# A change to a kernel

A Trainium2 kernel in raw Bass. Each change is traced through the code before it is run; then its result is given, and at the end why.

## The inputs

From the reference program:

~~~python
D_MODEL = 1024
BATCH = 1
SEQ = 1024
DEPTH = 1
N_MEM = 256
D_MIX = D_MODEL
CHUNK = 128
GM_GROUPS = 4
GM_WIDTH = D_MIX // 2
GM_DIM = GM_WIDTH // GM_GROUPS
SB_WIDTH = D_MIX - GM_WIDTH
SB_HEADS = 8
SB_HEAD_DIM = SB_WIDTH // SB_HEADS
Q_BLOCK = 128
IN_COLS = 2 * GM_WIDTH + 3 * SB_WIDTH
X_HEADS = 4
X_HEAD_DIM = D_MODEL // X_HEADS
D_FF = 4 * D_MODEL
EPS = 1e-6
kernel_name = "hybrid_gmlp_stickbreaking_memxattn_block"
_drawn_inputs = setup_inputs
def setup_inputs(seed: int = 0) -> dict:
    key = jax.random.key(seed)
    ks = jax.random.split(key, 20)
    f32 = jnp.float32
    def nrm(k, shape, scale):
        return jax.random.normal(k, shape, f32) * scale
    def gain(k, shape):
        return 1.0 + 0.02 * jax.random.normal(k, shape, f32)
    L = DEPTH
    return {
        "x": jax.random.normal(ks[0], (BATCH, SEQ, D_MODEL), f32),
        "mem": jax.random.normal(ks[1], (BATCH, N_MEM, D_MODEL), f32),
        "norm_mix_g": gain(ks[2], (L, D_MODEL)),
        "w_in": nrm(ks[3], (L, D_MODEL, IN_COLS), D_MODEL ** -0.5),
        "gm_v_norm_g": gain(ks[4], (L, GM_WIDTH)),
        "w_spatial": nrm(ks[5], (L, GM_GROUPS, CHUNK, CHUNK), 0.5 * CHUNK ** -0.5),
        "b_spatial": 1.0 + 0.01 * jax.random.normal(ks[6], (L, GM_GROUPS, CHUNK), f32),
        "head_norm_g": gain(ks[7], (L, D_MIX)),
        "w_out": nrm(ks[8], (L, D_MIX, D_MODEL), D_MIX ** -0.5),
        "norm_cross_g": gain(ks[9], (L, D_MODEL)),
        "norm_mem_g": gain(ks[10], (L, D_MODEL)),
        "w_cq": nrm(ks[11], (L, D_MODEL, D_MODEL), D_MODEL ** -0.5),
        "w_ckv": nrm(ks[12], (L, D_MODEL, 2 * D_MODEL), D_MODEL ** -0.5),
        "w_co": nrm(ks[13], (L, D_MODEL, D_MODEL), D_MODEL ** -0.5),
        "norm_ffn_g": gain(ks[14], (L, D_MODEL)),
        "w_ff1": nrm(ks[15], (L, D_MODEL, D_FF), D_MODEL ** -0.5),
        "w_ff2": nrm(ks[16], (L, D_FF, D_MODEL), D_FF ** -0.5),
        "norm_final_g": gain(ks[17], (D_MODEL,)),
    }
def setup_inputs(seed=0):
    import zlib
    import numpy as np
    out = dict(_drawn_inputs(seed))
    spreads = {}
    factors = {'norm_mix_g': 3.179,
     'gm_v_norm_g': 8.0,
     'b_spatial': 8.0,
     'head_norm_g': 3.79,
     'norm_cross_g': 8.0,
     'norm_mem_g': 8.0,
     'norm_ffn_g': 3.796,
     'norm_final_g': 2.864}
    for name, (base, spread) in spreads.items():
        noise = np.random.default_rng([zlib.crc32(name.encode()), seed]).standard_normal(out[name].shape)
        drawn = base * np.exp(spread * noise) if base else spread * noise
        out[name] = __import__('jax').numpy.asarray(drawn.astype(out[name].dtype))
    for name, factor in factors.items():
        out[name] = (out[name] * factor).astype(out[name].dtype)
    return out
~~~

## The kernel

This version passes the check below. Parts that the changes do not touch are left out, as marked.

~~~python
import concourse.bass as bass
from concourse import mybir
from concourse.alu_op_type import AluOpType as ALU
import numpy as np
F32 = mybir.dt.float32
F32R = mybir.dt.float32r
ACT = mybir.ActivationFunctionType
AX = mybir.AxisListType
P = 128
D = 1024
SEQ = 1024
TB = SEQ // P
KC = D // P
HALF = 512
GROUPS = 4
HEADS = 8
HD = 64
PAIRS = HEADS // 2
# ... lines 19 to 29 left out
N_V = 0
N_QK = N_V + 8
N_GV = N_QK + 4 * PAIRS
N_U = N_GV + 8
N_OUT = N_U + 8
N_CQ = N_OUT + 16
N_CK = N_CQ + 16
N_CV = N_CK + 16
N_CO = N_CV + 16
N_FF = N_CO + 16
# ... lines 40 to 46 stand in the diff
    def counted(m):
        if N_QK <= m < N_GV or N_CQ <= m < N_CV or m >= N_FF:
            return m % 2 == 0
        return m % 8 < 7
    return sum(counted(m) for m in range(n + 1))
# ... lines 52 to 57 stand in the diff
    base = (nc.sbuf_base + 31) // 32 * 32
    A0 = base
    B0 = A0 + 64 * KB
    H0 = B0 + 64 * KB
    WS0 = H0 + 32 * KB
    RAW0 = WS0 + 32 * KB
    MISC0 = RAW0 + 8 * KB
    misc_at = [MISC0]
    def at(name, shape, dtype, offset):
        return nc.alloc_sbuf_tensor_at(name, shape, dtype, offset=offset)
    def misc(name, shape, dtype=F32):
        t = at(name, shape, dtype, misc_at[0])
        misc_at[0] += (4 * int(np.prod(shape[1:])) + 31) // 32 * 32
        return t
    AT_ = at("actA", [P, 2, KC, SEQ], F32R, A0)
    BT_ = at("actB", [P, 2, KC, SEQ], F32R, B0)
    XSA = at("stageA", [P, KC, SEQ], F32, A0 + 32 * KB)
# ... lines 75 to 80 stand in the diff
    M_W = [896, 1024]
    BE_W = [640, 768, 896, 1024]
    MBUF = at("one_minus_beta", [P, sum(M_W)], F32, B0 + 48 * KB)
    NEGM = at("causal_neg", [P, P], F32, B0 + 48 * KB + 4 * sum(M_W))
    A_T_EVEN = misc_at[0]
    ATR = [misc("a_T_even", [P, 2, 7 * P], F32R), at("a_T_odd", [P, 2, SEQ], F32R, B0 + 56 * KB)]
# ... lines 87 to 98 stand in the diff
    MEMT = BT_[:, :, :, 0:N_MEM]
    K2T = BT_[:, :, :, N_MEM:2 * N_MEM]
    BF = at("actB_f32", [P, 2, KC, SEQ], F32, B0)
    def v2_at(part, mb, c):
        return BT_[:, part, 2 * mb + c, HALF:SEQ]
    def pt_at(v, part, mb):
        return BT_[:, part, 4 + 2 * (v % 2) + mb, HALF:SEQ]
    HID = at("hid_T", [P, 2, 4, SEQ], F32R, A0)
# ... lines 107 to 113 left out
    CG = misc("gains", [P, 5, KC])
# ... lines 115 to 118 left out
    G_MIX, G_HEAD, G_CROSS, G_MEM, G_FFN = range(5)
    PS = nc.alloc_psum_tensor("ps", [P, 8, HALF], F32)
    def f32(ap):
        return ap.bitcast(F32)
    S = {}
    def sem(name):
        S[name] = nc.alloc_semaphore(name)
        return S[name]
    raw_in = [sem(f"raw_in{i}") for i in range(RAW_SLOTS)]
    w_hi = sem("w_hi")
    w_lo_pool = sem("w_lo_pool")
    w_lo_dve = sem("w_lo_dve")
    w_used = sem("w_used")
    const_in = sem("const_in")
    const_made = sem("const_made")
    x_in = [sem(f"x_in{t}") for t in range(TB)]
    class Norm:
        def __init__(self, name):
            self.squared = sem(name + "_squared")
            self.mean = sem(name + "_mean")
            self.rstd = sem(name + "_rstd")
            self.scaled = sem(name + "_scaled")
            self.turned = sem(name + "_turned")
            self.hi = sem(name + "_hi")
            self.lo = sem(name + "_lo")
    n_x, n_h1, n_mem, n_h2, n_fin = (Norm(n) for n in ("x", "h1", "mem", "h2", "fin"))
    v_done, v_hi, v_lo = sem("v_done"), sem("v_hi"), sem("v_lo")
    proj_done, qk_hi, qk_lo, qk_now = sem("proj_done"), sem("qk_hi"), sem("qk_lo"), sem("qk_now_ready")
    z_done, z_masked, sig, scanned, a_done = sem("z_done"), sem("z_masked"), sem("sig"), sem("scanned"), sem("a_done")
# ... lines 148 to 154 stand in the diff
    a_squared, a_summed, a_mean, a_rstd, a_scaled = (sem("a_" + n) for n in ("squared", "summed", "mean", "rstd", "scaled"))
    mt_turned, mt_hi, mt_lo = sem("mt_turned"), sem("mt_hi"), sem("mt_lo")
    x2_in = [sem(f"x_again{t}") for t in range(TB)]
    wout_done, wout_added = sem("wout_done"), sem("wout_added")
    q2_done, q2_hi, q2_lo = sem("q2_done"), sem("q2_hi"), sem("q2_lo")
    mem_in = sem("mem_in")
    k2_done, k2_hi, k2_lo = sem("k2_done"), sem("k2_hi"), sem("k2_lo")
    v2_done, v2_hi, v2_lo = sem("v2_done"), sem("v2_hi"), sem("v2_lo")
    xs_done, xs_max, xs_neg, xs_exp, xs_inv, xs_prob = (sem("xs_" + n) for n in ("done", "max", "neg", "exp", "inv", "prob"))
    xt_done, xt_hi, xt_lo, xo_done, xo_hi, xo_lo = (sem(n) for n in ("xt_done", "xt_hi", "xt_lo", "xo_done", "xo_hi", "xo_lo"))
    down_done, down_added = sem("down_done"), sem("down_added")
    ff1_done, ff_relu, ff_sq, hid_hi, hid_lo = (sem(n) for n in ("ff1_done", "ff_relu", "ff_sq", "hid_hi", "hid_lo"))
    gf_in, y_made, y_out = sem("gf_in"), sem("y_made"), sem("y_out")
    def wait_lo(eng, n, more=0):
        eng.wait_ge(w_lo_dve if lo_on_vector(n) else w_lo_pool, lo_count(n) + more)
    def tok(tb, n=1):
        return slice(tb * P, (tb + n) * P)
    def xs(stage, tb):
        return stage[:, :, tok(tb)]
    def split_hi(out, src, gain=None):
        if gain is None:
            return nc.scalar.activation(out, src, ACT.Copy)
        return nc.scalar.activation(out, src, ACT.Copy, scale=gain)
    def split_lo(out, src, hi, gain=None):
        if gain is None:
            return nc.vector.tensor_tensor(out, src, f32(hi), ALU.subtract)
        return nc.vector.scalar_tensor_tensor(out, src, gain, f32(hi), ALU.mult, ALU.subtract)
    def freed(n):
        if n < N_QK:
            return (w_used, used_count(n)) if n < 7 else (v_done, TB)
        if n < N_GV:
            pair, j = divmod(n - N_QK, 4)
            return (w_used, used_count(n)) if j % 2 == 0 else (proj_done, 4 * pair + j + 1)
        for first, done in ((N_GV, gv_done), (N_U, u_done), (N_OUT, wout_done), (N_OUT + 8, wout_done), (N_CO, down_done), (N_CO + 8, down_done)):
# ... lines 189 to 200 left out
        return (w_used, used_count(n)) if kh == 0 else (ff1_done, 4 + f + 1)
    def place_free(n):
        if n < WS_SLOTS:
            return None
        if n < N_QK + 4:
            return freed(n - 8)
# ... lines 207 to 224 stand in the diff
    def unit_of(w, kh, c):
        return w.rearrange("(k p) n -> p k n", p=P)[:, 4 * kh:4 * kh + 4, bass.ds(c, P)]
    block = nc.Block()
    with block:
        @block.sync
        def _(sp):
            def load(n, src, more=0, unit=False):
# ... lines 232 to 236 left out
                sp.dma_start(dst, src).then_inc(raw_in[n % 4], 16)
# ... lines 238 to 278 left out
        def _(pool):
# ... lines 280 to 287 left out
            def row_rstd(norm, tb, width=D, src=SS, dst=RS):
# ... lines 289 to 291 left out
                pool.tensor_tensor(dst[:, tb:tb + 1], dst[:, tb:tb + 1], NEGH[:, 0:1], ALU.pow).then_inc(norm.rstd, 1)
# ... lines 293 to 299 left out
            for j in range(4):
                weight_lo(pool, N_QK + j)
            def weigh(u, s):
                tb = s % TB
                w = (tb + 1) * P
# ... lines 305 to 323 stand in the diff
            def group_rstd(which, tb, n, width, summed, mean, rstd):
                pool.wait_ge(summed, tb + 1)
                s, r = ST[:, 0, which, tb, 0:n], ST[:, 1, which, tb, 0:n]
# ... lines 327 to 335 stand in the diff
                if tb == TB - 1:
                    for n in range(N_CQ, N_CQ + 2):
                        weight_lo(pool, n)
                row_rstd(n_h1, tb)
            for n in range(N_CQ + 2, N_CQ + 8):
                weight_lo(pool, n)
# ... lines 342 to 372 left out
        def _(act):
# ... lines 374 to 380 left out
            def evac_turned(norm, tb, dst, gain, count0=0):
                for b in range(2):
                    act.wait_ge(norm.turned, 2 * tb + b + 1)
                    for k in range(4 * b, 4 * b + 4):
                        last = split_hi(dst[:, 0, k, tok(tb)], PS[:, 2 + b, tok(k % 4)], CG[:, gain, k:k + 1])
# ... lines 386 to 407 left out
            for j in range(4):
                weight_hi(act, N_QK + j)
            evac_v(TB - 1)
            def evac_proj(j, i4, dst, bank):
                act.wait_ge(proj_done, i4 + j + 1)
# ... lines 413 to 418 stand in the diff
                    n = min(4, tb + 1 - 4 * g) * P
                    count = groups_before(s) + g + 1 + g24
                    act.wait_ge(t_done, count)
                    if g == 0 and not (isinstance(u, int) and u < 2):
                        act.wait_ge(pv_done, u - 1)
                    split_hi(ATR[tb % 2][:, 0, g * HALF:g * HALF + n], PS[:, 4 + g, 0:n]).then_inc(at_hi, 1)
            def sigmoids(u, s):
                tb = s % TB
                w = (tb + 1) * P
                z0 = 2 * (s % 2)
                m0, b0 = sum(M_W[:s % 2]), sum(BE_W[:s % 4])
                zp = PS[:, z0:z0 + 2, :].rearrange("p b n -> p (b n)")[:, 0:w]
                act.wait_ge(z_masked, u + 1)
                nc.scalar.activation(BEBUF[:, b0:b0 + w], zp, ACT.Sigmoid, scale=Z_SCALE).then_inc(sig, 1)
                if not (isinstance(u, int) and u < 2):
                    act.wait_ge(a_done, u - 1)
                nc.scalar.activation(MBUF[:, m0:m0 + w], zp, ACT.Sigmoid, scale=-Z_SCALE).then_inc(sig, 1)
            act.wait_ge(v_lo, TB)
            for u in range(4):
# ... lines 438 to 508 stand in the diff
            def evac_merged(i, tb, half):
                act.wait_ge(mt_turned, i + 1)
                for k in range(4):
                    last = split_hi(AT_[:, 0, 4 * half + k, tok(tb)], PS[:, 2 + i % 2, tok(k)],
                                    CG[:, G_HEAD, 4 * half + k:4 * half + k + 1])
# ... lines 514 to 528 stand in the diff
                square_a(tb)
            gelu_u(5)
            evac_merged(4, 4, 1)
            evac_merged(5, 0, 0)
            gelu_u(6)
# ... lines 534 to 692 left out
        def _(dve):
# ... lines 694 to 716 left out
            def lo_proj(j, i4, dst, bank):
                dve.wait_ge(qk_hi, i4 + j + 1)
                half = slice((j % 2) * HALF, (j % 2 + 1) * HALF)
                split_lo(dst[:, j // 2, 1, half], PS[:, bank, :], dst[:, j // 2, 0, half]).then_inc(qk_lo, 1)
            def take_qk(i, half):
                dve.wait_ge(z_done, 16 * i)
                dve.wait_ge(qk_lo, 4 * i + 4)
                t = slice(half * HALF, (half + 1) * HALF)
                nc.vector.tensor_copy(QKC[:, :, :, t], QKN[:, :, :, t]).then_inc(qk_now, 1)
            for j in range(4):
                lo_proj(j, 0, QKC, 4 + j)
            def scan(u, s):
                w = (s % TB + 1) * P
                m0 = sum(M_W[:s % 2])
                dve.wait_ge(sig, 2 * u + 2)
                m = MBUF[:, m0:m0 + w][:, ::-1]
                nc.vector.tensor_tensor_scan(m, m, m, 1.0, ALU.mult, ALU.bypass).then_inc(scanned, 1)
            def sum_o(u, s, head):
                dve.wait_ge(pv_done, u + 1)
                nc.vector.tensor_reduce(O[:, s % TB, bass.ds(head * HD, HD)], PS[:, 6, 0:2 * HD].rearrange("p (a d) -> p d a", a=2),
                                        AX.X, ALU.add).then_inc(o_done, 1)
            def lo_a(s, g24):
                tb = s % TB
                for g in range(1 if tb < 4 else 2):
                    n = min(4, tb + 1 - 4 * g) * P
                    dve.wait_ge(at_hi, groups_before(s) + g + 1 + g24)
                    keys = slice(g * HALF, g * HALF + n)
                    split_lo(ATR[tb % 2][:, 1, keys], PS[:, 4 + g, 0:n], ATR[tb % 2][:, 0, keys]).then_inc(at_lo, 1)
            def mask(u, s):
                tb = s % TB
                b, c = 2 * (s % 2) + tb // 4, (tb % 4) * P
                dve.wait_ge(z_done, u + 1)
                nc.vector.tensor_tensor(PS[:, b, c:c + P], PS[:, b, c:c + P], NEGM[:, :], ALU.add).then_inc(z_masked, 1)
            dve.wait_ge(const_made, 5)
            for u in range(5):
                if u >= 4:
                    lo_a(u - 4, 0)
# ... lines 754 to 783 stand in the diff
            def group_scale(which, tb, n, rstd, tile, done):
                dve.wait_ge(rstd, tb + 1)
# ... lines 786 to 807 stand in the diff
                    c = 4 * half + k
                    last = split_lo(AT_[:, 1, c, tok(tb)], PS[:, 2 + i % 2, tok(k)], AT_[:, 0, c, tok(tb)], CG[:, G_HEAD, c:c + 1])
                last.then_inc(mt_lo, 1)
            def gate(half, g):
                dve.wait_ge(mix_done, 4 * half + g + 1)
                dve.wait_ge(u_gelu, 4 * half + 4)
                u = U[:, 4 * half:4 * half + 4, tok(g)]
                nc.vector.scalar_tensor_tensor(u, PS[:, 4 + g, :].rearrange("p (c d) -> p c d", c=4), BSP[:, g:g + 1], u,
                                               ALU.add, ALU.mult).then_inc(gated, 1)
            def finish_a(half):
                for tb in range(4 * half, 4 * half + 4):
                    group_sum(a_squared, 2, tb, GROUPS, a_summed)
                    if tb > 4 * half:
# ... lines 821 to 827 stand in the diff
            lo_merged(4, 4, 1)
            lo_merged(5, 0, 0)
            lo_merged(6, 5, 1)
            lo_merged(7, 1, 0)
# ... lines 832 to 974 left out
        def _(pe):
            mm = nc.tensor.matmul
            def three(out, w_hi_, w_lo_, m_hi, m_lo, first, last, between=iter(())):
                mm(out, w_hi_, m_hi, start=first, stop=False)
                next(between, None)
                mm(out, w_hi_, m_lo, start=False, stop=False)
                next(between, None)
                return mm(out, w_lo_, m_hi, start=False, stop=last)
            def turn(chunk, bank, ks):
                for q, k in enumerate(ks):
                    last = nc.tensor.transpose(PS[:, bank, tok(q)], chunk(k), ident[:, :])
                return last
# ... lines 987 to 992 left out
            def token_major(src, tb, bank, n0, done, last_block):
                for k in range(KC):
                    if tb == 0:
                        wait_lo(pe, n0 + k)
                    last = three(PS[:, bank, :], src[:, 0, k, tok(tb)], src[:, 1, k, tok(tb)], WS[:, k, 0, :], WS[:, k, 1, :],
                                 k == 0, k == KC - 1)
                    if last_block and k < KC - 1:
                        last.then_inc(w_used, 1)
                last.then_inc(done, 1)
            def feature_major(src, bank, place, n0, more, cols, done, first_half, last_half):
                for k in range(KC):
# ... lines 1004 to 1007 left out
                    last = three(PS[:, bank, 0:width], w[:, 0, :], w[:, 1, :], src[:, 0, k, cols], src[:, 1, k, cols], k == 0, k == KC - 1)
                    if last_half and k == 3:
                        last.then_inc(w_used, 1)
                last.then_inc(done, 1)
# ... lines 1012 to 1015 left out
            for tb in range(TB):
                pe.wait_ge(n_x.lo, 2 * tb + 2)
                if tb >= 2:
                    pe.wait_ge(v_lo, tb - 1)
# ... lines 1020 to 1027 stand in the diff
                    if j % 2 == 0 and k % 4 == 0:
                        wait_lo(pe, N_QK + place, 4 * pair)
                    w = WS[:, place, :, tok(k % 4)]
                    last = three(PS[:, bank, :], w[:, 0, :], w[:, 1, :], AT_[:, 0, k, halves[j % 2]], AT_[:, 1, k, halves[j % 2]],
                                 k == 0, k == KC - 1, between)
                    if j % 2 == 1 and k == 3:
                        last.then_inc(w_used, 1)
# ... lines 1035 to 1046 stand in the diff
                rows = slice(HD * hh, HD * hh + HD)
                w = (tb + 1) * P
                for b in range(1 if w <= HALF else 2):
                    keys = slice(b * HALF, min(w, (b + 1) * HALF))
                    last = three(PS[:, 2 * (s % 2) + b, 0:keys.stop - keys.start],
                                 QKC[rows, 0, 0, tok(tb)], QKC[rows, 0, 1, tok(tb)], QKC[rows, 1, 0, keys], QKC[rows, 1, 1, keys], True, True, between)
                last.then_inc(z_done, 1)
            def turn_a(u, s, g24, between=iter(())):
# ... lines 1055 to 1057 left out
                for g in range(1 if tb < 4 else 2):
                    if not (isinstance(u, int) and u == 0) and g <= (s - 1) % TB // 4:
                        pe.wait_ge(at_lo, groups_before(s - 1) + g + 1 + g24)
                    for k in range(4 * g, min(4 * g + 4, tb + 1)):
                        next(between, None)
                        last = nc.tensor.transpose(PS[:, 4 + g, tok(k % 4)], BEBUF[:, b0 + k * P:b0 + (k + 1) * P], ident[:, :])
                    last.then_inc(t_done, 1)
            def values(u, s, g24, head):
                tb = s % TB
                if s:
                    pe.wait_ge(o_done, u)
                for sb in range(tb + 1):
                    if sb % 4 == 0:
                        pe.wait_ge(at_lo, groups_before(s) + sb // 4 + 1 + g24)
                    for part in range(2):
                        last = mm(PS[:, 6, 0:2 * HD], ATR[tb % 2][:, part, tok(sb)], VHL[:, sb, head, :],
                                  start=sb == 0 and part == 0, stop=sb == tb and part == 1)
                        if sb == tb and part == 1:
                            last.then_inc(pv_done, 1)
                        yield
            pe.wait_ge(v_lo, TB)
            for u in range(4):
# ... lines 1080 to 1114 stand in the diff
                merged_at[tb, half] = i
                if half == 1:
                    pe.wait_ge(os_scaled, tb + 1)
                else:
                    pe.wait_ge(a_scaled, tb + 1)
                if i >= 2:
                    pe.wait_ge(mt_lo, i - 1)
                else:
# ... lines 1123 to 1140 stand in the diff
                if tb == 4:
                    mix(0)
            mix(1)
            turn_merged(7, 1)
            turn_merged(3, 0)
            pe.wait_ge(u_gelu, TB)
# ... lines 1147 to 1296 left out
~~~

## The check

Each version is built for the chip and then run in the instruction-level simulator with its race detector on. The run must end, and the outputs must be finite and agree with the reference within bounds. A version can fail by a data race, a semaphore race, a deadlock, NaN or inf, wrong values, a read of memory that it has not written, or a refusal by the build. The simulator fills memory that was never written with NaN and refuses most reads of bytes that still belong to an earlier tile.

## Change 1, to the kernel above

~~~diff
--- before.py
+++ after.py
@@ -40,7 +40,7 @@
 RAW_SLOTS = 4
 WS_SLOTS = 8
 def lo_on_vector(n):
-    return N_GV + 4 <= n < N_CQ or N_CO + 8 <= n < N_FF or N_CK + 8 <= n < N_CO and n % 2 == 1
+    return N_U <= n < N_CQ or N_CO + 8 <= n < N_FF or N_CK + 8 <= n < N_CO and n % 2 == 1
 def lo_count(n):
     return sum(lo_on_vector(m) == lo_on_vector(n) for m in range(n + 1))
 def used_count(n):
@@ -52,6 +52,21 @@
 def groups_before(s):
     head, tb = divmod(s, TB)
     return head * 12 + (tb if tb < 4 else 4 + 2 * (tb - 4))
+PARTS = {0: ((1, 3), (1, 4)), 1: ((1, 5), (1, 6)), 2: ((1, 7),),
+         3: ((2, 0), (2, 1)), 4: ((2, 2), (2, 3)), 5: ((2, 4), (2, 5)), 6: ((2, 6), (2, 7)),
+         7: ((3, 0), (3, 1), (3, 2)), 8: ((3, 3), (3, 4), (3, 5)), 9: ((3, 6), (3, 7)),
+         11: ((0, 0), (0, 1)), 12: ((0, 2), (0, 3)), 13: ((0, 4), (0, 5)), 14: ((0, 6), (0, 7)), 15: ((1, 0), (1, 1), (1, 2))}
+EVACUATE = {2: 1, 6: 2, 9: 3, 14: 0}
+V_STEPS = (3, 3, 3, 3, 3, 2, 2, 1)
+V_START = 12
+def v_chunks(pair, t):
+    step = 16 * (pair - (PAIRS - 2)) + t - V_START
+    for tb, n in enumerate(V_STEPS):
+        if 0 <= step < n:
+            each = -(-KC // n)
+            return [(tb, k) for k in range(each * step, min(KC, each * (step + 1)))]
+        step -= n
+    return []
 def build(nc, x, mem, norm_mix_g, w_in, gm_v_norm_g, w_spatial, b_spatial, head_norm_g, w_out,
           norm_cross_g, norm_mem_g, w_cq, w_ckv, w_co, norm_ffn_g, w_ff1, w_ff2, norm_final_g, y):
     KB = 1024
@@ -75,6 +90,7 @@
     XSB = at("stageB", [P, KC, SEQ], F32, B0 + 32 * KB)
     H = at("h", [P, TB, D], F32, H0)
     WS = at("w_split", [P, WS_SLOTS, 2, HALF], F32R, WS0)
+    WGV = at("w_split_gv", [P, 4, 2, HALF], F32R, H0)
     RAW = at("w_raw", [P, RAW_SLOTS, HALF], F32, RAW0)
     VHL = at("v_parts", [P, TB, HEADS, 2 * HD], F32R, B0)
     O = at("attn_out", [P, TB, HALF], F32, B0 + 32 * KB)
@@ -87,12 +103,13 @@
     BEBUF = at("beta", [P, sum(BE_W)], F32, WS0 + 16 * KB)
     QKN = at("qk_next", [P, 2, 2, SEQ], F32R, H0)
     QKC = at("qk_now", [P, 2, 2, SEQ], F32R, H0 + 16 * KB)
-    VN = at("v_norm", [P, 2, TB, HALF], F32R, B0)
+    VN = at("v_norm", [P, TB, 2, HALF], F32R, B0)
+    GV = at("v_gelu", [P, TB, 2, HALF], F32, B0)[:, :, 0, :]
     U = at("u_gated", [P, TB, HALF], F32, B0 + 48 * KB)
     WT = at("w_spatial_T", [P, 2, GROUPS, P], F32R, H0 + 16 * KB)
     WSP = at("w_spatial_masked", [P, GROUPS, P], F32, H0 + 20 * KB)
     GB = at("v_gain", [P, HALF], F32, H0 + 22 * KB)
-    GV = at("gelu_v", [P, 2, HALF], F32, H0 + 24 * KB)
+    SQV = at("squares_v", [P, HALF], F32, H0 + 24 * KB)
     SQ = at("squares", [P, HALF], F32, H0 + 28 * KB)
     ST = at("stats", [P, 2, 3, TB, HEADS], F32, H0 + 30 * KB)
     XM = [at("mem_tile0", [P, KC, P], F32, A0 + 7 * 4 * KB), at("mem_tile1", [P, KC, P], F32, A0 + 32 * KB + 7 * 4 * KB)]
@@ -148,7 +165,7 @@
     t_done, at_hi, at_lo, pv_done, o_done = sem("t_done"), sem("at_hi"), sem("at_lo"), sem("pv_done"), sem("o_done")
     wsp_in, wsp_masked, wt_turned, wt_hi, wt_lo = (sem(n) for n in ("wsp_in", "wsp_masked", "wt_turned", "wt_hi", "wt_lo"))
     gb_in = sem("gb_in")
-    gv_done, gv_gelu, gv_squared, gv_summed, gv_mean, gv_rstd = (sem("gv_" + n) for n in ("done", "gelu", "squared", "summed", "mean", "rstd"))
+    gv_done, gv_copied, gv_gelu, gv_squared, gv_summed, gv_mean, gv_rstd = (sem("gv_" + n) for n in ("done", "copied", "gelu", "squared", "summed", "mean", "rstd"))
     gv_gained, gv_scaled, vn_hi, vn_lo = sem("gv_gained"), sem("gv_scaled"), sem("vn_hi"), sem("vn_lo")
     os_squared, os_summed, os_mean, os_rstd, os_scaled = (sem("o_" + n) for n in ("squared", "summed", "mean", "rstd", "scaled"))
     u_done, u_gelu, mix_done, gated = sem("u_done"), sem("u_gelu"), sem("mix_done"), sem("gated")
@@ -207,18 +224,23 @@
         if n < N_GV + 4:
             return freed(n - 4)
         if n < N_GV + 8:
+            return qk_now, 2 * (PAIRS - 1)
+        if N_U + 4 <= n < N_U + 8:
             return t_done, 24 * PAIRS
         return freed(n - 8)
+    def place_of(n):
+        if N_GV + 4 <= n < N_GV + 8:
+            return WGV[:, n - N_GV - 4]
+        return WS[:, n % 4 if N_QK <= n < N_GV else n % 8]
     def weight_hi(act, n):
         act.wait_ge(raw_in[n % 4], 16 * (n // 4 + 1))
         free = place_free(n)
         if free:
             act.wait_ge(*free)
-        split_hi(WS[:, n % 8 if not N_QK <= n < N_GV else n % 4, 0, :], RAW[:, n % 4, :]).then_inc(w_hi, 1)
+        split_hi(place_of(n)[:, 0, :], RAW[:, n % 4, :]).then_inc(w_hi, 1)
     def weight_lo(eng, n):
         eng.wait_ge(w_hi, n + 1)
-        place = n % 8 if not N_QK <= n < N_GV else n % 4
-        return eng.tensor_tensor(WS[:, place, 1, :], RAW[:, n % 4, :], f32(WS[:, place, 0, :]), ALU.subtract).then_inc(
+        return eng.tensor_tensor(place_of(n)[:, 1, :], RAW[:, n % 4, :], f32(place_of(n)[:, 0, :]), ALU.subtract).then_inc(
             w_lo_dve if lo_on_vector(n) else w_lo_pool, 1)
     def cols_of(w, k, c):
         return w[k * P:(k + 1) * P, c:c + HALF]
@@ -305,19 +327,21 @@
                 m0, b0 = sum(M_W[:s % 2]), sum(BE_W[:s % 4])
                 pool.wait_ge(scanned, u + 1)
                 pool.tensor_tensor(BEBUF[:, b0:b0 + w - 1], BEBUF[:, b0:b0 + w - 1], MBUF[:, m0 + 1:m0 + w], ALU.mult).then_inc(a_done, 1)
+            for j in range(4):
+                weight_lo(pool, N_QK + 4 + j)
             for u in range(1, 4):
                 weigh(u - 1, u - 1)
-            with pool.Fori(0, PAIRS - 1) as i:
+            with pool.Fori(0, PAIRS - 2) as i:
                 for t in range(16):
                     weigh(16 * i + 3 + t, (3 + t) % 16)
-                    if t < 2:
-                        for j in (2 * t, 2 * t + 1):
-                            pool.wait_ge(w_hi, N_QK + 4 + j + 1 + 4 * i)
+                    if t in (5, 12):
+                        for j in ((0, 1) if t == 5 else (2, 3)):
+                            pool.wait_ge(w_hi, N_QK + 8 + j + 1 + 4 * i)
                             pool.tensor_tensor(WS[:, j, 1, :], RAW[:, j, :], f32(WS[:, j, 0, :]), ALU.subtract).then_inc(w_lo_pool, 1)
-            for t in range(12 + 1):
-                weigh(16 * (PAIRS - 1) + 3 + t, (3 + t) % 16)
-                if t < 4:
-                    weight_lo(pool, N_GV + t)
+            for t in range(16 + 12 + 1):
+                weigh(16 * (PAIRS - 2) + 3 + t, (3 + t) % 16)
+                for k in {5: (0, 1), 11: (2, 3), 12: (4, 5), 13: (6, 7)}.get(t, ()):
+                    weight_lo(pool, N_GV + k)
             pool.wait_ge(wsp_in, 16)
             pool.affine_select(out=WSP[:, :, :], in_=WSP[:, :, :], compare_op=ALU.is_ge, fill=0.0, base=0,
                                pattern=[[0, GROUPS], [-1, P]], channel_multiplier=1).then_inc(wsp_masked, 1)
@@ -327,9 +351,15 @@
                 pool.tensor_scalar(r, s, 1.0 / width, EPS, ALU.mult, ALU.add).then_inc(mean, 1)
                 pool.wait_ge(mean, tb + 1)
                 pool.tensor_tensor(r, r, NEGH[:, 0:n], ALU.pow).then_inc(rstd, 1)
+            pool.wait_ge(gb_in, 16)
             for tb in range(TB):
                 group_rstd(1, tb, HEADS, HD, os_summed, os_mean, os_rstd)
                 group_rstd(0, tb, GROUPS, P, gv_summed, gv_mean, gv_rstd)
+                pool.tensor_tensor(GV[:, tb, :], GV[:, tb, :], GB[:, :], ALU.mult).then_inc(gv_gained, 1)
+                pool.wait_ge(os_rstd, tb + 1)
+                o = O[:, tb, :].rearrange("p (g d) -> p g d", g=HEADS)
+                r = ST[:, 1, 1, tb, 0:HEADS].rearrange("p (g a) -> p g a", a=1).to_broadcast([P, HEADS, HD])
+                pool.tensor_tensor(o, o, r, ALU.mult).then_inc(os_scaled, 1)
             for tb in range(TB):
                 group_rstd(2, tb, GROUPS, P, a_summed, a_mean, a_rstd)
             for tb in range(TB):
@@ -413,6 +443,8 @@
                 split_hi(dst[:, j // 2, 0, (j % 2) * HALF:(j % 2 + 1) * HALF], PS[:, bank, :]).then_inc(qk_hi, 1)
             for j in range(4):
                 evac_proj(j, 0, QKC, 4 + j)
+            for j in range(4):
+                weight_hi(act, N_QK + 4 + j)
             def attn_a_hi(u, s, g24):
                 tb = s % TB
                 for g in range(1 if tb < 4 else 2):
@@ -438,71 +470,57 @@
                 if u >= 3:
                     attn_a_hi(u - 3, u - 3, 0)
                 sigmoids(u, u)
-            with act.Fori(0, PAIRS - 1) as i:
+            with act.Fori(0, PAIRS - 2) as i:
                 for t in range(16):
                     s = 1 + t
                     attn_a_hi(16 * i + s, s % 16, 24 * i + 24 * (s // 16))
-                    if t < 2:
-                        for j in (2 * t, 2 * t + 1):
-                            act.wait_ge(raw_in[j], 16 * (N_QK // 4 + 2) + 16 * i)
+                    if t in (4, 11):
+                        for j in ((0, 1) if t == 4 else (2, 3)):
+                            act.wait_ge(raw_in[j], 16 * (N_QK // 4 + 3) + 16 * i)
                             if j % 2 == 0:
-                                act.wait_ge(w_used, used_count(N_QK + j) + 2 * i)
+                                act.wait_ge(w_used, used_count(N_QK + 4 + j) + 2 * i)
                             else:
-                                act.wait_ge(proj_done, 4 * i + j + 1)
+                                act.wait_ge(proj_done, 4 * i + 4 + j + 1)
                             split_hi(WS[:, j, 0, :], RAW[:, j, :]).then_inc(w_hi, 1)
-                    if t in (2, 4, 7, 10):
-                        j = (2, 4, 7, 10).index(t)
-                        evac_proj(j, 4 * i + 4, QKN, 7)
                     sigmoids(16 * i + 4 + t, (4 + t) % 16)
-            for t in range(12 + 3):
-                s = 1 + t
-                last = PAIRS - 1
-                attn_a_hi(16 * last + s, s, 24 * last)
-                if t < 4:
-                    weight_hi(act, N_GV + t)
-                if t < 12:
-                    sigmoids(16 * last + 4 + t, 4 + t)
-            act.wait_ge(z_done, 16 * PAIRS)
-            act.dma_start(WSP[:, :, :], w_spatial.rearrange("g t s -> t g s")).then_inc(wsp_in, 16)
-            act.dma_start(GB[:, :], gm_v_norm_g.rearrange("(a n) -> a n", a=1).to_broadcast([P, HALF])).then_inc(gb_in, 16)
-            for tb in range(4):
-                act.dma_start(H[:, tb, :], x[tok(tb), :]).then_inc(x2_in[tb], 16)
-            for k in range(4, KC):
-                weight_hi(act, N_GV + k)
-            def square_o(tb):
-                act.wait_ge(o_done, 16 * PAIRS)
-                if tb:
-                    act.wait_ge(gv_summed, tb)
-                nc.scalar.activation(SQ[:, :], O[:, tb, :], ACT.Square).then_inc(os_squared, 1)
-            def gelu_v(tb):
-                act.wait_ge(gv_done, tb + 1)
-                if tb >= 2:
-                    act.wait_ge(vn_lo, tb - 1)
-                nc.scalar.activation(GV[:, tb % 2, :], PS[:, tb % 2, :], ACT.Gelu_apprx_tanh).then_inc(gv_gelu, 1)
-            def square_v(tb):
-                act.wait_ge(gv_gelu, tb + 1)
-                act.wait_ge(os_summed, tb + 1)
-                nc.scalar.activation(SQ[:, :], GV[:, tb % 2, :], ACT.Square).then_inc(gv_squared, 1)
-            def hi_v(tb):
-                act.wait_ge(gv_scaled, tb + 1)
-                split_hi(VN[:, 0, tb, :], GV[:, tb % 2, :]).then_inc(vn_hi, 1)
-            for tb in range(TB):
-                if tb == 2:
-                    act.wait_ge(wt_turned, 1)
-                    split_hi(WT[:, 0, :, :], PS[:, 2, :].rearrange("p (g t) -> p g t", g=GROUPS)).then_inc(wt_hi, 1)
-                if tb < TB - 2:
-                    square_o(tb)
-                    gelu_v(tb)
-                    square_v(tb)
-                    hi_v(tb)
-            gelu_v(TB - 2)
+                    if t == 14:
+                        act.wait_ge(qk_now, 2 * i + 2)
+                    if t in EVACUATE:
+                        evac_proj(EVACUATE[t], 4 * i + (8 if t > 10 else 4), QKN, 7)
+            for pair in range(PAIRS - 2, PAIRS):
+                last = pair == PAIRS - 1
+                for t in range(15 if last else 16):
+                    s = 1 + t
+                    attn_a_hi(16 * pair + s, s % 16, 24 * pair + 24 * (s // 16))
+                    if not last:
+                        for k in {4: (0, 1), 10: (2, 3), 12: (4, 5, 6, 7)}.get(t, ()):
+                            weight_hi(act, N_GV + k)
+                    if not last or t < 12:
+                        sigmoids(16 * pair + 4 + t, (4 + t) % 16)
+                    if not last and t in EVACUATE and t < 10:
+                        evac_proj(EVACUATE[t], 4 * pair + 4, QKN, 7)
+                    if last and t == 13:
+                        act.wait_ge(z_done, 16 * PAIRS)
+                        act.dma_start(WSP[:, :, :], w_spatial.rearrange("g t s -> t g s")).then_inc(wsp_in, 16)
+                        act.dma_start(GB[:, :], gm_v_norm_g.rearrange("(a n) -> a n", a=1).to_broadcast([P, HALF])).then_inc(gb_in, 16)
             for k in range(KC):
                 weight_hi(act, N_U + k)
-            gelu_v(TB - 1)
-            for tb in range(TB - 2, TB):
-                square_o(tb)
-                square_v(tb)
-                hi_v(tb)
+            def norm_step(s):
+                if s < TB:
+                    if s == 0:
+                        act.wait_ge(o_done, 16 * PAIRS)
+                    else:
+                        act.wait_ge(os_summed, s)
+                    nc.scalar.activation(SQ[:, :], O[:, s, :], ACT.Square).then_inc(os_squared, 1)
+                    act.wait_ge(gv_copied, s + 1)
+                    nc.scalar.activation(GV[:, s, :], GV[:, s, :], ACT.Gelu_apprx_tanh).then_inc(gv_gelu, 1)
+                    act.wait_ge(gv_gelu, s + 1)
+                    if s:
+                        act.wait_ge(gv_summed, s)
+                    nc.scalar.activation(SQV[:, :], GV[:, s, :], ACT.Square).then_inc(gv_squared, 1)
+                if s:
+                    act.wait_ge(gv_scaled, s)
+                    split_hi(VN[:, s - 1, 1, :], GV[:, s - 1, :]).then_inc(vn_hi, 1)
             def gelu_u(tb):
                 act.wait_ge(u_done, tb + 1)
                 nc.scalar.activation(U[:, tb, :], PS[:, tb % 2, :], ACT.Gelu_apprx_tanh).then_inc(u_gelu, 1)
@@ -514,15 +532,20 @@
                 last.then_inc(mt_hi, 1)
             def square_a(tb):
                 act.wait_ge(gated, 4 * (tb // 4 + 1))
-                act.wait_ge(a_summed if tb else gv_summed, tb or TB)
+                act.wait_ge(a_summed if tb else os_summed, tb or TB)
                 nc.scalar.activation(SQ[:, :], U[:, tb, :], ACT.Square).then_inc(a_squared, 1)
-            gelu_u(0)
-            gelu_u(1)
-            evac_merged(0, 0, 1)
-            gelu_u(2)
-            evac_merged(1, 1, 1)
-            gelu_u(3)
-            evac_merged(2, 2, 1)
+            act.wait_ge(wt_turned, 1)
+            split_hi(WT[:, 0, :, :], PS[:, 2, :].rearrange("p (g t) -> p g t", g=GROUPS)).then_inc(wt_hi, 1)
+            for i in range(4):
+                norm_step(2 * i)
+                norm_step(2 * i + 1)
+                gelu_u(i)
+                if i == 0:
+                    for tb in range(4):
+                        act.dma_start(H[:, tb, :], x[tok(tb), :]).then_inc(x2_in[tb], 16)
+                else:
+                    evac_merged(i - 1, i - 1, 1)
+            norm_step(TB)
             gelu_u(4)
             evac_merged(3, 3, 1)
             for tb in range(4):
@@ -754,30 +777,38 @@
                 mask(u, u)
                 if u >= 1:
                     scan(u - 1, u - 1)
-            with dve.Fori(0, PAIRS - 1) as i:
+            with dve.Fori(0, PAIRS - 2) as i:
                 for t in range(16):
                     sum_o(16 * i + t, t, 2 * i + t // 8)
                     lo_a((t + 1) % 16, 24 * i + 24 * ((t + 1) // 16))
-                    if t in (2, 4, 7, 10):
-                        lo_proj((2, 4, 7, 10).index(t), 4 * i + 4, QKN, 7)
                     mask(16 * i + 5 + t, (5 + t) % 16)
                     scan(16 * i + 4 + t, (4 + t) % 16)
-                    if t == 10:
-                        take_qk(i + 1, 0)
-                    if t == 11:
-                        take_qk(i + 1, 1)
-            last_pair = PAIRS - 1
-            for t in range(16):
-                u = 16 * last_pair + t
-                sum_o(u, t, 2 * last_pair + t // 8)
-                if t < 15:
-                    lo_a(1 + t, 24 * last_pair)
-                if t < 11:
-                    mask(u + 5, 5 + t)
-                if t < 12:
-                    scan(u + 4, 4 + t)
-            for k in range(4, KC):
-                weight_lo(dve, N_GV + k)
+                    if t in EVACUATE:
+                        lo_proj(EVACUATE[t], 4 * i + (8 if t > 10 else 4), QKN, 7)
+                    if t in (10, 11):
+                        take_qk(i + 1, t - 10)
+            for pair in range(PAIRS - 2, PAIRS):
+                last = pair == PAIRS - 1
+                for t in range(16):
+                    u = 16 * pair + t
+                    sum_o(u, t, 2 * pair + t // 8)
+                    if u + 1 < 16 * PAIRS:
+                        lo_a((1 + t) % 16, 24 * (pair + (1 + t) // 16))
+                    if u + 5 < 16 * PAIRS:
+                        mask(u + 5, (5 + t) % 16)
+                    if u + 4 < 16 * PAIRS:
+                        scan(u + 4, (4 + t) % 16)
+                    if not last and t in EVACUATE and t < 10:
+                        lo_proj(EVACUATE[t], 4 * pair + 4, QKN, 7)
+                    if not last and t in (10, 11):
+                        take_qk(pair + 1, t - 10)
+                    chunks = v_chunks(pair, t)
+                    if chunks and chunks[-1][1] == KC - 1:
+                        tb = chunks[-1][0]
+                        dve.wait_ge(gv_done, tb + 1)
+                        nc.vector.tensor_copy(GV[:, tb, :], PS[:, 7, :]).then_inc(gv_copied, 1)
+            for k in range(KC):
+                weight_lo(dve, N_U + k)
             def group_sum(src_sem, which, tb, n, done):
                 dve.wait_ge(src_sem, tb + 1)
                 nc.vector.tensor_reduce(ST[:, 0, which, tb, 0:n], SQ[:, :].rearrange("p (g d) -> p g d", g=n), AX.X, ALU.add).then_inc(done, 1)
@@ -786,22 +817,18 @@
                 v = tile.rearrange("p (g d) -> p g d", g=n)
                 r = ST[:, 1, which, tb, 0:n].rearrange("p (g a) -> p g a", a=1).to_broadcast([P, n, HALF // n])
                 nc.vector.tensor_tensor(v, v, r, ALU.mult).then_inc(done, 1)
-            dve.wait_ge(gb_in, 16)
-            for tb in range(TB):
-                if tb == 2:
-                    dve.wait_ge(wt_hi, 1)
-                    split_lo(WT[:, 1, :, :], PS[:, 2, :].rearrange("p (g t) -> p g t", g=GROUPS), WT[:, 0, :, :]).then_inc(wt_lo, 1)
-                if tb == TB - 2:
-                    for k in range(KC):
-                        weight_lo(dve, N_U + k)
-                group_sum(os_squared, 1, tb, HEADS, os_summed)
-                group_sum(gv_squared, 0, tb, GROUPS, gv_summed)
-                group_scale(1, tb, HEADS, os_rstd, O[:, tb, :], os_scaled)
-                nc.vector.tensor_tensor(GV[:, tb % 2, :], GV[:, tb % 2, :], GB[:, :], ALU.mult).then_inc(gv_gained, 1)
-                dve.wait_ge(gv_gained, tb + 1)
-                group_scale(0, tb, GROUPS, gv_rstd, GV[:, tb % 2, :], gv_scaled)
-                dve.wait_ge(vn_hi, tb + 1)
-                split_lo(VN[:, 1, tb, :], GV[:, tb % 2, :], VN[:, 0, tb, :]).then_inc(vn_lo, 1)
+            def norm_step(s):
+                if s < TB:
+                    group_sum(os_squared, 1, s, HEADS, os_summed)
+                    group_sum(gv_squared, 0, s, GROUPS, gv_summed)
+                if s:
+                    tb = s - 1
+                    dve.wait_ge(gv_gained, tb + 1)
+                    group_scale(0, tb, GROUPS, gv_rstd, GV[:, tb, :], gv_scaled)
+                    dve.wait_ge(vn_hi, tb + 1)
+                    split_lo(VN[:, tb, 0, :], GV[:, tb, :], VN[:, tb, 1, :]).then_inc(vn_lo, 1)
+            dve.wait_ge(wt_hi, 1)
+            split_lo(WT[:, 1, :, :], PS[:, 2, :].rearrange("p (g t) -> p g t", g=GROUPS), WT[:, 0, :, :]).then_inc(wt_lo, 1)
             def lo_merged(i, tb, half):
                 dve.wait_ge(mt_hi, i + 1)
                 for k in range(4):
@@ -821,7 +848,12 @@
                         group_scale(2, tb - 1, GROUPS, a_rstd, U[:, tb - 1, :], a_scaled)
                 group_scale(2, 4 * half + 3, GROUPS, a_rstd, U[:, 4 * half + 3, :], a_scaled)
             for i in range(4):
-                lo_merged(i, i, 1)
+                norm_step(2 * i)
+                norm_step(2 * i + 1)
+                if i:
+                    lo_merged(i - 1, i - 1, 1)
+            norm_step(TB)
+            lo_merged(3, 3, 1)
             for g in range(GROUPS):
                 gate(0, g)
             finish_a(0)
@@ -1020,8 +1052,8 @@
                 token_major(AT_, tb, tb % 2, N_V, v_done, tb == TB - 1)
                 if tb + 2 < TB:
                     turn_block(n_x, tb + 2, XSA)
-            def project(j, ks, pair, bank, between=iter(())):
-                for k in ks:
+            def project(chunks, pair, bank, between=iter(())):
+                for j, k in chunks:
                     place = 2 * (j // 2) + k // 4
                     if k == 0 and not (isinstance(pair, int) and pair == 0):
                         pe.wait_ge(qk_lo, 4 * pair + j)
@@ -1035,12 +1067,25 @@
                     if k == KC - 1:
                         last.then_inc(proj_done, 1)
             for j in range(4):
-                project(j, range(KC), 0, 4 + j)
+                project([(j, k) for k in range(KC)], 0, 4 + j)
+            def v_product(chunks, between):
+                for tb, k in chunks:
+                    if k == 0:
+                        pe.wait_ge(*((gv_copied, tb) if tb else (qk_lo, 4 * PAIRS)))
+                    if tb == 0:
+                        wait_lo(pe, N_GV + k)
+                    w = place_of(N_GV + k)
+                    last = three(PS[:, 7, :], AT_[:, 0, k, tok(tb)], AT_[:, 1, k, tok(tb)], w[:, 0, :], w[:, 1, :],
+                                 k == 0, k == KC - 1, between)
+                    if k == KC - 1:
+                        last.then_inc(gv_done, 1)
+                    elif tb == TB - 1:
+                        last.then_inc(w_used, 1)
             def logits(u, s, pair, between=iter(())):
                 hh, tb = divmod(s, TB)
                 if isinstance(u, int) and u == 0:
                     pe.wait_ge(qk_lo, 4)
-                elif s in (0, TB // 2 - 1) and not isinstance(u, int):
+                elif s in (0, TB // 2 - 1) and not (isinstance(pair, int) and pair == 0):
                     pe.wait_ge(qk_now, 2 * pair - 1 + (s > 0))
                 if not (isinstance(u, int) and u < 2):
                     pe.wait_ge(sig, 2 * u - 2)
@@ -1080,35 +1125,35 @@
                 logits(u, u, 0)
                 if u >= 3:
                     turn_a(u - 3, u - 3, 0)
-            PARTS = {1: (0, range(4)), 2: (0, range(4, 8)), 3: (1, range(4)), 4: (1, range(4, 8)),
-                     5: (2, range(3)), 6: (2, range(3, 6)), 7: (2, range(6, 8)), 8: (3, range(3)), 9: (3, range(3, 6)), 10: (3, range(6, 8))}
-            with pe.Fori(0, PAIRS - 1) as i:
+                for t in ((11,), (12,), (13, 14), (15,))[u]:
+                    project(PARTS[t], 1, 7)
+            with pe.Fori(0, PAIRS - 2) as i:
                 for t in range(16):
                     value_steps = values(16 * i + t, t, 24 * i, 2 * i + t // TB)
                     logits(16 * i + 4 + t, (4 + t) % 16, i + (4 + t) // 16)
                     turn_a(16 * i + 1 + t, (1 + t) % 16, 24 * i + 24 * (t // 15), value_steps)
-                    if t in PARTS:
-                        project(*PARTS[t], i + 1, 7, value_steps)
+                    project(PARTS.get(t, ()), i + (2 if t > 10 else 1), 7, value_steps)
                     for _ in value_steps:
                         pass
                 pe.wait_ge(o_done, 16 * i + 16)
-            for t in range(16):
-                u = 16 * (PAIRS - 1) + t
-                value_steps = values(u, t, 24 * (PAIRS - 1), 2 * (PAIRS - 1) + t // TB)
-                if t < 12:
-                    logits(u + 4, 4 + t, PAIRS - 1)
-                if t < 15:
-                    turn_a(u + 1, 1 + t, 24 * (PAIRS - 1), value_steps)
-                for _ in value_steps:
-                    pass
+            for pair in range(PAIRS - 2, PAIRS):
+                for t in range(16):
+                    u = 16 * pair + t
+                    value_steps = values(u, t, 24 * pair, 2 * pair + t // TB)
+                    if u + 4 < 16 * PAIRS:
+                        logits(u + 4, (4 + t) % 16, pair + (4 + t) // 16)
+                    if u + 1 < 16 * PAIRS:
+                        turn_a(u + 1, (1 + t) % 16, 24 * (pair + t // 15), value_steps)
+                    if pair < PAIRS - 1 and t < 10:
+                        project(PARTS[t], pair + 1, 7, value_steps)
+                    v_product(v_chunks(pair, t), value_steps)
+                    for _ in value_steps:
+                        pass
+                if pair < PAIRS - 1:
+                    pe.wait_ge(o_done, 16 * pair + 16)
             pe.wait_ge(sig, 2 * 16 * PAIRS)
-            for tb in range(TB):
-                if tb >= 2:
-                    pe.wait_ge(gv_gelu, tb - 1)
-                token_major(AT_, tb, tb % 2, N_GV, gv_done, tb == TB - 1)
-                if tb == 1:
-                    pe.wait_ge(wsp_masked, 1)
-                    turn(lambda g: WSP[:, g, :], 2, range(GROUPS)).then_inc(wt_turned, 1)
+            pe.wait_ge(wsp_masked, 1)
+            turn(lambda g: WSP[:, g, :], 2, range(GROUPS)).then_inc(wt_turned, 1)
             merged_at = {}
             def turn_merged(tb, half):
                 i = len(merged_at)
@@ -1123,18 +1168,19 @@
                     pe.wait_ge(wt_lo, 1)
                 turn(lambda k: (O if half else U)[:, tb, tok(k)], 2 + i % 2, range(4)).then_inc(mt_turned, 1)
             def mix(half):
-                pe.wait_ge(vn_lo, TB)
+                pe.wait_ge(vn_lo, 4 * half + 4)
                 for g in range(GROUPS):
                     if half == 0:
-                        pe.wait_ge((at_lo, at_lo, o_done, qk_lo)[g], (24 * PAIRS, 24 * PAIRS, 16 * PAIRS, 4 * PAIRS)[g])
+                        pe.wait_ge((at_lo, at_lo, o_done, gv_copied)[g], (24 * PAIRS, 24 * PAIRS, 16 * PAIRS, TB)[g])
                     else:
                         pe.wait_ge(gated, g + 1)
-                    v = VN[:, :, 4 * half:4 * half + 4, tok(g)]
-                    three(PS[:, 4 + g, :], WT[:, 0, g, :], WT[:, 1, g, :], v[:, 0], v[:, 1], True, True).then_inc(mix_done, 1)
+                    v = VN[:, 4 * half:4 * half + 4, :, tok(g)]
+                    three(PS[:, 4 + g, :], WT[:, 0, g, :], WT[:, 1, g, :], v[:, :, 1], v[:, :, 0], True, True).then_inc(mix_done, 1)
             AFTER_U = {1: [(0, 1)], 2: [(1, 1)], 3: [(2, 1)], 4: [(3, 1)], 5: [(4, 1), (0, 0)], 6: [(5, 1), (1, 0)],
                        7: [(6, 1), (2, 0)]}
             for tb in range(TB):
-                pe.wait_ge(u_gelu if tb >= 2 else gv_gelu, tb - 1 if tb >= 2 else TB)
+                if tb >= 2:
+                    pe.wait_ge(u_gelu, tb - 1)
                 token_major(AT_, tb, tb % 2, N_U, u_done, tb == TB - 1)
                 for at_tb, half in AFTER_U.get(tb, ()):
                     turn_merged(at_tb, half)
~~~

### Trace

1. Hunks in order.
 - `lo_on_vector`: N_GV+4..N_GV+7 move from the vector to the pool count.
 - New tables: `PARTS`, `EVACUATE`, `V_STEPS`, `v_chunks`.
 - Buffers: `WGV` at H0 (16 KiB); `VN` becomes [P,TB,2,HALF]; `GV` becomes a view at B0; `SQV` at H0+24K.
 - Semaphore `gv_copied` is added; `place_free` changes and `place_of` is added.
 - Pool: pair-1 weight lows move before the loop; the loop has PAIRS-2 trips; the gain multiply and O scaling move to pool.
 - ACT: pair-1 weight highs move before the loop; evacuation follows `EVACUATE`; `norm_step` is added.
 - DVE: the same reordering, plus copies of bank 7 to `GV`.
 - PE: `project` takes chunk lists and starts pair 1 in the prologue; `v_product` runs in bank 7; `mix` operands change.

2. `WGV` against `QKN`. Both start at H0, and QKN [P,2,2,SEQ] fp32 is 16 KiB, the same span. Could ACT overwrite live QKN? `return qk_now, 2 * (PAIRS - 1)` waits for 6. `take_qk` runs for pairs 1, 2 and 3, twice each, so 6 is the last copy out of QKN. Pair 2 evacuates only j=1,2,3 (t<10), before those copies. That overlay closes.

3. `GV` and `VN` against `VHL`. Each tb block of VHL is 8·128·4 = 4096 bytes. GV[tb] takes the first 2048, which is heads 0 to 3. `v_chunks(2,12)` gives step 0, and tb 0 ends at step 2, pair 2 t=14. Heads there are 2·2+t//8, so 4 or above. Heads 0..3 ended in pair 1, earlier on PE than the `gv_done` that DVE waits for. VN[tb,1] covers heads 4..7 and is written after ACT's `act.wait_ge(o_done, 16 * PAIRS)`. No live head is hit.

4. Chunk coverage. V_STEPS sums to 20, and the steps are pair 2 t=12..15 plus pair 3 t=0..15, also 20. For n=3, `each` is 3: k 0..2, 3..5, 6..7. For n=2, fours; for n=1, all eight. Every tb gets k=0..7.

5. Schedule of the projections in `PARTS`. Key 2 ends j=1, key 6 ends j=2, key 9 ends j=3, key 14 ends j=0. `EVACUATE = {2: 1, 6: 2, 9: 3, 14: 0}` matches those ends inside a loop trip. With t=14, i4 is 4i+8: trip i=0 evacuates j=0 of pair 2 and trip i=1 evacuates j=0 of pair 3. Trip i=0 at t=2 evacuates j=1 of pair 1.

 Which instruction evacuates j=0 of pair 1 (i4=4)? It is produced before the loop, so the prologue must supply it.

6. PE prologue by hand. `for t in ((11,), (12,), (13, 14), (15,))[u]: project(PARTS[t], 1, 7)`:
 - u=0: (0,0),(0,1). At k=0, pair is the int 1, so the guard passes and `pe.wait_ge(qk_lo, 4 * pair + j)` waits for 4.
 - u=1: (0,2),(0,3).
 - u=2: (0,4)..(0,7); at k=7 `proj_done` becomes 5.
 - u=3: (1,0),(1,1),(1,2). At k=0 the wait is qk_lo ≥ 5.

7. Who increments `qk_lo`? Only `lo_proj` in the printed code. Its first use is `for j in range(4): lo_proj(j, 0, QKC, 4 + j)`, taking qk_lo to 4. DVE then enters `for u in range(5):`, whose printed body is `lo_a` for u=4, `mask(u, u)` and `scan(u - 1, u - 1)`. There is no `lo_proj`. The next is inside the Fori at t=2, `lo_proj(1, 4, QKN, 7)`. So the fifth increment must come from the loop.

8. Can ACT or DVE reach that point without PE?
 - ACT prologue: `evac_proj(j, 0, QKC, 4 + j)` four times, `weight_hi(act, N_QK + 4 + j)` four times, then the `for u in range(4):` body of `attn_a_hi` (u=3) and `sigmoids`. No `evac_proj(0, 4, QKN, 7)` appears. The hunk begins at the first line of that body and the new-side line numbers step by exactly the shown additions, so nothing is hidden between.
 - DVE at u=4 runs `mask(4, 4)`, which has `dve.wait_ge(z_done, 5)`. PE has issued only `logits` 0..3 by u=3, so z_done is 4. The fifth comes from the Fori at t=0, after PE's stuck wait.
 - Even past the mask, `sum_o(0, ...)` waits for pv_done 1, which `values` gives only in PE's Fori.
 - Even past that, `lo_proj(1, 4, ...)` has `dve.wait_ge(qk_hi, 6)`. qk_hi comes from `evac_proj`. With j=0 skipped, the count after the initial four can reach only 5 on the j=1 evacuation, and that itself waits for proj_done 6, which needs PE's (1,7).

9. Is the stop reachable without an earlier block? Pair-1 weights: `place_free(N_QK+4+j)` returns `freed(N_QK+j)`, met by the pair-0 projections; the lows come from pool `weight_lo(pool, N_QK + 4 + j)` before its `weigh`. PE's u=3 `logits` needs sig ≥ 4, from ACT's sigmoids 0 and 1, which need masks 0 and 1 only. `turn_a(0,0,0)` has no at_lo wait at u=0. Left-out load lines could only block PE sooner, not release it. PE arrives at qk_lo ≥ 5 with qk_lo held at 4.

10. Remaining places, briefly. `mix` reads `v[:, :, 1]` as high and `v[:, :, 0]` as low, matching `norm_step`'s writes. The new pool multiplies touch only SBUF tensors, so GpSimd's exclusion from PSUM, stated by the Trainium skill's PSUM page, is respected. The H load after `gelu_u(0)` follows u_done 1, behind PE's last use of WGV. None of these is met before step 9's stop.

11. Weighing. The overlays hold, but the prologue projects pair 1's j=0 into bank 7 and no engine evacuates it. PE's wait for qk_lo 5 needs an increment that DVE can make only after PE moves on. This holds on every schedule and comes early. The forecast is a cycle of waits, found by the simulator stopping.

Verdict before the run: it deadlocks (chance of passing: 3 in 100).

### Result

The version deadlocked.

~~~text
DeadlockException: Deadlock detected!
simulate(): machine quiescent with 26 timeline(s) still parked — deadlock:
  core 0 I-10753: parked on SemWait { wait: SyncWait { sync_type: semaphore, id: 105, ant_name: Some("w_lo_pool"), wait_mode: sem_ge_reg, wait_value: None, wait_reg: Some("SP_tmp_121") }, receive_overhead_ns: 0 }
  core 0 I-1431: parked on SemWait { wait: SyncWait { sync_type: semaphore, id: 165, ant_name: Some("t_done"), wait_mode: sem_ge_reg, wait_value: None, wait_reg: Some("Activation_tmp_1427") }, receive_overhead_ns: 4 }
  core 0 I-3258: parked on SemWait { wait: SyncWait { sync_type: semaphore, id: 160, ant_name: Some("z_done"), wait_mode: sem_ge_imm, wait_value: Some(5), wait_reg: None }, receive_overhead_ns: 7 }
  core 0 I-5491: parked on SemWait { wait: SyncWait { sync_type: semaphore, id: 158, ant_name: Some("qk_lo"), wait_mode: sem_ge_imm, wait_value: Some(5), wait_reg: None }, receive_overhead_ns: 29 }
[cut]
~~~

## Trying a fix

Steps 6 to 8 found this: `qk_lo` 5 is PE's wait and `z_done` 5 is DVE's `mask(4, 4)`. The rest is cut. The repair must supply the prologue evacuation on ACT and DVE, with DVE's half before `mask(4, 4)`; at u=3 both can reach it.

~~~diff
--- before.py
+++ after.py
@@ -471,4 +471,6 @@
                     attn_a_hi(u - 3, u - 3, 0)
                 sigmoids(u, u)
+                if u == 3:
+                    evac_proj(0, 4, QKN, 7)
             with act.Fori(0, PAIRS - 2) as i:
                 for t in range(16):
@@ -778,4 +780,6 @@
                 if u >= 1:
                     scan(u - 1, u - 1)
+                if u == 3:
+                    lo_proj(0, 4, QKN, 7)
             with dve.Fori(0, PAIRS - 2) as i:
                 for t in range(16):
~~~

`evac_proj` needs `proj_done` 5, which PE gives at u=2, and `lo_proj` needs only `qk_hi` 5, so `qk_lo` reaches 5 without PE's next projection. The loop's waits for 6, 7, 8 and `take_qk`'s 8 then match. Bank 7 is guarded by `qk_lo` on each reuse. The first write of QKN now comes earlier, and left-out lines of SP or a later overlay may still hide a fault; the recounted printed waits make a pass likely. Chance of passing: 83 in 100.

The patched version failed with a data race.

~~~text
RaceCondition: Single-core race (core 0)
READ(squares_73) without proper synchronization with prior op WRITE(squares_73) which is Activation instruction #381, but this READ is only synchronized with Activation instructions through #380.
Prior Instruction I-1993 : ACT Activation wait:S[o_summed]>=1 out=[dt.float32@squares_73_set:[[512, 128], [1, 512]]] in=[dt.float32@attn_out_58_set+512:[[4096, 128], [1, 512]], 0, 1, 0] func=ActivationFunctionType.Square  update:S[o_squared]++1
Current Instruction I-4023 : DVE TensorReduce wait:S[gv_squared]>=1 out=[dt.float32@stats_74_set:[[384, 128], [1, 4]]] in=[dt.float32@squares_73_set:[[512, 128], [128, 4], [1, 128]]] op=AluOpType.add axis=AxisListType.X  update:S[gv_summed]++1
~~~

### A second try, on top of the first

The first try cured its fault: PE and DVE are past the projections, and a race it hid shows. DVE I-4023, which waits for `gv_squared` 1 and updates `gv_summed`, reads `squares_73` (`SQ`). ACT I-1993 is the `os_squared` square of block 1, writing `SQ` after `o_summed` 1. Change 1 moved the `gv_squared` output from `SQ` to `SQV`, so ACT no longer waits for `gv_summed` before rewriting `SQ`. But `group_sum` still reads `SQ[:, :]` for every caller. It therefore races, and would sum squares of `O` in place of those of `GV`. The repair must make the `gv_squared` sum alone read `SQV`; the `os_squared` and `a_squared` squares still go to `SQ`. A source argument does that. Making ACT wait longer would stop the race but leave the sums wrong.

~~~diff
--- before.py
+++ after.py
@@ -814,7 +814,7 @@
             for k in range(KC):
                 weight_lo(dve, N_U + k)
-            def group_sum(src_sem, which, tb, n, done):
+            def group_sum(src_sem, which, tb, n, done, squares=SQ):
                 dve.wait_ge(src_sem, tb + 1)
-                nc.vector.tensor_reduce(ST[:, 0, which, tb, 0:n], SQ[:, :].rearrange("p (g d) -> p g d", g=n), AX.X, ALU.add).then_inc(done, 1)
+                nc.vector.tensor_reduce(ST[:, 0, which, tb, 0:n], squares[:, :].rearrange("p (g d) -> p g d", g=n), AX.X, ALU.add).then_inc(done, 1)
             def group_scale(which, tb, n, rstd, tile, done):
                 dve.wait_ge(rstd, tb + 1)
@@ -825,5 +825,5 @@
                 if s < TB:
                     group_sum(os_squared, 1, s, HEADS, os_summed)
-                    group_sum(gv_squared, 0, s, GROUPS, gv_summed)
+                    group_sum(gv_squared, 0, s, GROUPS, gv_summed, SQV)
                 if s:
                     tb = s - 1
~~~

`SQV` is rewritten only after `gv_summed` s, and `SQ` only after `os_summed` s or, in `square_a(0)`, `os_summed` 8, so both buffers are guarded by the sum that reads them. No count or space changes. Later overlays of H0, where left-out loads of `H` cover `SQV` and `GB`, rest on waits not printed and could hide a third fault; the printed chains through `vn_lo` and `mix_done` should cover them. Chance of passing: 84 in 100.

The patched version passed the check.

The run confirms both patches together, not on a chip. They cure both faults, keep the whole change and add no excess order. No third fault showed; that the left-out `H` loads are safely ordered rests on the run alone. "It therefore races" holds for block 0 alone: later, `act.wait_ge(gv_scaled, s)` follows the sum. "`SQ` only after `os_summed`" is false: for tb above 0, `square_a` waits for `a_summed`. The first try's "guarded by `qk_lo` on each reuse" holds only for the projections and the first block of `v_product`: for tb above 0, `v_product` waits for `gv_copied`, and so does `mix(0)` before it writes bank 7. No printed place remains to mend.

## Why change 1 failed

The rule comes from the code: a wait needs an increment that can be reached without passing that wait. Before the change, each loop trip evacuated the four projections it made, and none of those four was started before the loop. A chip would hang too: the Trainium skill's page on hangs lists unsatisfiable semaphore waits as a cause. The patch is a cure, since QKN also gets its data.

The second fault has its own rule: when a producer's buffer moves, its reader and the wait that frees the buffer must move with it. Before the change both squares shared `SQ`, and `square_o` waited for `gv_summed` before it wrote there. The wrong buffer gives wrong sums on every block, whatever the order.

The trace in hindsight. The forecast was right. Steps 6 to 8 decided it, and they hold.

Step 9's doubt about left-out lines is settled: PE did reach the qk_lo wait.

The trace missed the second fault, which the first try's run showed. Step 1 lists `SQV` as a new buffer, but no step follows it to its reader, `group_sum`.

To carry over. When software pipelining moves the first project stage into a prologue, check that every consumer engine has a matching prologue step, and count each semaphore at the first wait. When a producer's output buffer is renamed, check its reader as well.
